# A change to a kernel

A Trainium2 kernel in raw Bass. Each change is traced through the code before it is run; then its result is given, and at the end why.

## The inputs

From the reference program:

~~~python
D_MODEL = 1024
BATCH = 1
SEQ = 512
DEPTH = 2
CHUNK = 64
N_MIXERS = 2
RWKV_HEAD = 64
RWKV_HEADS = D_MODEL // RWKV_HEAD
DECAY_LORA = 64
AAA_LORA = 64
MV_LORA = 32
GATE_LORA = 160
GN_EPS = 64e-5
CONV_WIDTH = 31
FFN_CONV_WIDTH = 3
D_FF = 2816
MEM_TOKENS = 256
XATTN_HEADS = 4
XATTN_HEAD_DIM = D_MODEL // XATTN_HEADS
NORM_EPS = 1e-6
LN_EPS = 1e-5
DEPTH_2 = 1
Q_BLOCK = 128
GLA_HEADS = 4
GLA_DK = 64
GLA_DV = 128
GLA_LOWRANK = 16
GLA_TAU = 16.0
FOX_HEADS = 8
FOX_HD = 64
CONV_W = 3
EPS = 1e-6
GLA_WIDTH = GLA_HEADS * GLA_DV
FOX_WIDTH = FOX_HEADS * FOX_HD
IN_SPLITS = (GLA_HEADS * GLA_DK, GLA_HEADS * GLA_DK, GLA_WIDTH, GLA_WIDTH, GLA_LOWRANK,
             FOX_WIDTH, FOX_WIDTH, FOX_WIDTH, FOX_HEADS, D_MODEL, D_MODEL)
IN_COLS = sum(IN_SPLITS)
IN_OFFSETS = tuple(int(v) for v in np.cumsum(IN_SPLITS)[:-1])
_drawn_inputs = setup_inputs
def setup_inputs(seed=0):
    out = dict(first_inputs(seed))
    for name, value in second_inputs(seed + 1).items():
        if name != "x":
            out[name + "_2"] = value
    return out
def setup_inputs(seed=0):
    import zlib
    import numpy as np
    out = dict(_drawn_inputs(seed))
    spreads = {}
    factors = {'mem_norm_g': 4.211,
     'norm_xattn_g': 6.365,
     'rwkv_w1': 2.908,
     'rwkv_w2': 2.832,
     'rwkv_ln_b': 3.326,
     'conv_b_in': 4.234,
     'conv_ln_b': 4.352,
     'conv_b_out': 2.736,
     'norm_mix_g_2': 3.566,
     'gla_alpha_b_2': 3.462,
     'gla_out_norm_g_2': 8.0,
     'fox_q_norm_g_2': 8.0,
     'fox_k_norm_g_2': 8.0,
     'gate_b_2': 3.801,
     'norm_ffn_g_2': 12.033,
     'conv_b_2': 16.646,
     'norm_final_g_2': 7.821}
    for name, (base, spread) in spreads.items():
        noise = np.random.default_rng([zlib.crc32(name.encode()), seed]).standard_normal(out[name].shape)
        drawn = base * np.exp(spread * noise) if base else spread * noise
        out[name] = __import__('jax').numpy.asarray(drawn.astype(out[name].dtype))
    for name, factor in factors.items():
        out[name] = (out[name] * factor).astype(out[name].dtype)
    return out
~~~

## The kernel

This version passes the check below. Parts that the changes do not touch are left out, as marked.

~~~python
from contextlib import ExitStack
import numpy as np
import concourse.bass as bass
from concourse import mybir
F32 = mybir.dt.float32
F32R = mybir.dt.float32r
ALU = mybir.AluOpType
ACT = mybir.ActivationFunctionType
AX = mybir.AxisListType
P = 128
D = 1024
KT = D // P
T = 512
# ... lines 14 to 18 left out
CH = 64
NCH = T // CH
CONVW = 31
# ... lines 22 to 92 left out
class Chain:
    def __init__(self, eng, sem):
        self.eng, self.sem, self.base, self.n, self.at = eng, sem, 0, 0, None
    def step(self, ins):
        ins.then_inc(self.sem, 1)
        self.n += 1
    def wait(self, back=0):
        v = self.base + self.n - back
        self.eng.wait_ge(self.sem, v if self.at is None else self.at + v)
    def enter(self, i, stride):
        self.base, self.n, self.at = self.base + self.n, 0, i * stride
    def leave(self, rounds, stride):
        assert self.n == stride, (self.n, stride)
        self.base, self.n, self.at = self.base + stride * rounds, 0, None
# ... lines 107 to 113 left out
    def norm(self, stage, split=True):
        n = KT if split else 0
        self.take(stage, sq=KT, rstd=1, split=n, val=n)
    def __call__(self, stage, what):
        return self.first[stage, what]
def build_program(nc, dram):
    plan = Plan()
# ... lines 121 to 132 left out
        plan.take(stage, tile=n)
# ... lines 134 to 173 left out
    with ctx:
# ... lines 175 to 177 left out
        def at(name, shape, dtype, offset):
            assert offset + size(shape) <= nc.sbuf_usable_end, (name, offset)
            return nc.alloc_sbuf_tensor_at(name, shape, dtype, offset=offset)
# ... lines 181 to 184 left out
        def sem(name):
            return ctx.enter_context(nc.semaphore(name))
# ... lines 187 to 192 left out
        acth = place("acth", [P, KT, T], F32R)
# ... lines 194 to 200 left out
        tmp = place("tmp", [P, 2, T])
        sq_at = cursor[0]
        sq = place("sq", [P, 2, T])
        rstd_at = cursor[0]
        rstd = place("rstd", [P, T])
        zone = cursor[0]
        ident, ones, blk64 = (common[:, j * P:(j + 1) * P] for j in range(3))
        b_eps, b_ln, b_gn, b_rn, b_q, b_eps2 = (eps[:, j:j + 1] for j in range(6))
        MU = {"r": 0, "w": 1, "k": 2, "v": 3, "a": 4, "g": 5}
# ... lines 210 to 215 left out
        seq = {n: place("seq_" + n, [P, 16, 4, CH]) for n in "wakr"}
        v_at = cursor[0]
        seq["v"] = place("seq_v", [P, 16, 4, CH])
        yx_at = cursor[0]
        mixl = {0: place("mixl", [P, KT, T], F32R), 1: actl}
        mixh = {0: at("mixh", [P, KT, T], F32R, v_at), 1: acth}
        bsel = at("bsel", [P, 4, P], F32, rstd_at)
        midh = at("midh", [P, T], F32R, sq_at)
        parts = at("parts", [P, KT, T], F32, v_at - 32768)
        gbuf = at("gbuf", [P, 2, T], F32, v_at - 16384)
        midl = at("midl", [P, T], F32R, sq_at + 2048)
        gmidh = place("gmidh", [P, 2, T], F32R)
        gmidl = place("gmidl", [P, 2, T], F32R)
        bonus = place("bonus", [8, 2, T])
        plast = place("plast", [P, 16, 4])
        selk = place("selk", [P, 4, 8])
        kk, cs = (at("prep_" + n, [P, 4, T], F32, xt_at + 8192 * j) for j, n in enumerate(("kk", "cs")))
        pp, pi, pt = (at("prep_" + n, [P, 2, T], F32, yx_at + 4096 * j) for j, n in enumerate(("pp", "pi", "pt")))
        room = [[act_at, act_at + 32768], [yx_at, yx_at + 16384], [xt_at, xt_at + 16384], [tmp_at, tmp_at + 10240]]
        def core(name, shape):
            r = next(r for r in room if r[0] + size(shape) <= r[1])
            r[0] += size(shape)
            return at("core_" + name, shape, F32, r[0] - size(shape))
# ... lines 239 to 245 left out
        c_core = core("consts", [P, CONST_COLS["c_core"]])
        BB, KB, VB = (core(n, [P, 4, P]) for n in ("bb", "kb", "vb"))
        XX, UU, SS = (core(n, [P, 4, P]) for n in ("x", "u", "s"))
        VT, AD, ND, T1, AO32, AO64 = (both(n, [P, 4, P]) for n in ("vt", "ad", "nd", "t1", "ao32", "ao64"))
        CC = both("c", [P, 4, CH])
# ... lines 251 to 258 stand in the diff
        vals = place("vals", [P, KT, MEM])
        vtok = place("vtok", [P, 2, D])
        delta1 = place("delta1", [P, 2, T])
        smax, snegm, ssum, srec = (place("soft_" + n, [P, 4, 4]) for n in ("max", "negm", "sum", "rec"))
        cursor[0] = zone + 32768
# ... lines 264 to 268 left out
        assert cursor[0] == yx_at
        cursor[0] = yx_at + 2048
# ... lines 271 to 273 left out
        headl = at("headl", [P, KT, T], F32R, zone + 32768)
        cursor[0] = zone
# ... lines 276 to 279 left out
        delta2 = at("delta2", [P, 2, T], F32, cu_at)
        acc_y, acc_x = (at("acc_" + n, [P, T], F32, cu_at + 8256 + 2048 * j) for j, n in enumerate("yx"))
        cursor[0] = zone + 49152
# ... lines 283 to 287 left out
        cursor[0] = zone + 24576
# ... lines 289 to 314 left out
        yh, yl = at("yh", [P, KT, T], F32R, zone), at("yl", [P, KT, T], F32R, zone + 16384)
        delta4 = at("delta4", [P, 2, T], F32, zone + 32768)
# ... lines 317 to 319 left out
        psum = ctx.enter_context(nc.psum_tensor("psum", [P, 8, T], F32))
        bank = [psum[:, i, :] for i in range(8)]
# ... lines 322 to 330 left out
        evacuated = sem("evacuated")
        omu_ready, h_ready, part_ready = sem("omu_ready"), sem("h_ready"), sem("part_ready")
        sq_ready, sq_used = sem("sq_ready"), sem("sq_used")
        rstd_ready = sem("rstd_ready")
        val_ready, hi_ready, lo_ready = sem("val_ready"), sem("hi_ready"), sem("lo_ready")
# ... lines 336 to 338 left out
        bsel_in, kss_ready, rn_ready, bsel_mm, kk_ready = (
            sem(n) for n in ("bsel_in", "kss_ready", "rn_ready", "bsel_mm", "kk_ready"))
        scan_ready, decay_ready = sem("scan_ready"), sem("decay_ready")
        bonus_mm = sem("bonus_mm")
        prep_done = sem("prep_done")
# ... lines 344 to 350 stand in the diff
        vt_mm, vt_ready = sem("vt_mm"), sem("vt_ready")
        sc_mm, smax_ready, p_exp, p_ready = sem("sc_mm"), sem("smax_ready"), sem("p_exp"), sem("p_ready")
        pt_mm, pt_v, pt_a = sem("pt_mm"), sem("pt_v"), sem("pt_a")
        conv_ready, gate_ready = sem("conv_ready"), sem("gate_ready")
        diag_ready, tap_mm, tap_ready = sem("diag_ready"), sem("tap_mm"), sem("tap_ready")
# ... lines 356 to 367 left out
        UC = SLOTS
        SC = 2
        def numbered(*names):
            return {n: 2 * j + 1 for j, n in enumerate(names)}
# ... lines 372 to 397 left out
        def _(pool):
            pool.sem_inc(split_done, UC)
            pool.memset(zero[:, :], 0.0).then_inc(zero_ready, 1)
            pool.wait_ge(zero_ready, 1)
            with pool.Fori(0, UNITS // SLOTS) as i:
                for s in range(SLOTS):
                    pool.wait_ge(units_used, i * SLOTS + s + 1)
                    pool.wait_ge(raw_in[s], i * 16 + 16)
                    pool.tensor_tensor(wh[:, s, :], raw[:, s, :],
                                       zero[:, :].to_broadcast([P, BLOCKS * P]), ALU.add).then_inc(split_hi, 1)
# ... lines 408 to 411 left out
        def _(pe):
            pe.sem_inc(units_used, UC)
            pe.sem_inc(sq_used, SC)
            pe.sem_inc(core_pe, NCPE)
            pe.sem_inc(bonus_mm, SC)
# ... lines 417 to 425 left out
            def part(stage, k):
                pe.wait_ge(lo_ready, plan(stage, "split") + k + 1 + SC)
# ... lines 428 to 627 left out
            def prepare(r, ahead, what, groups=(0, 1)):
# ... lines 629 to 631 left out
                for g in groups:
# ... lines 633 to 642 left out
                    for j, q in enumerate((2 * g, 2 * g + 1)):
# ... lines 644 to 663 left out
            for j in range(KT):
                u, t = UNIT0["g2"] + j // 4, plan("g2", "tile") + j
                part("gmid", 1)
                if j % 4 == 0:
                    split_unit(u)
                free_bank(t)
                for b in range(2):
# ... lines 671 to 696 stand in the diff
            def values_by_token(l):
                for mt in range(2):
                    for c in range(2):
                        for j in range(4):
                            ins = pe.transpose(bank[4 + 2 * mt + c][:, j * P:(j + 1) * P],
# ... lines 702 to 710 left out
            def attention(l):
# ... lines 712 to 718 left out
                dense(f"q{l}", f"norm_x{l}", acth, actl, units=4)
# ... lines 720 to 722 left out
                dense(f"q{l}", f"norm_x{l}", acth, actl, units=4, skip=4)
# ... lines 724 to 959 left out
        def _(act):
# ... lines 961 to 979 left out
            def mix_part(k, name):
                act.activation(parts[:, k, :], x(k), ACT.Identity,
                               scale=omu[:, bass.ds(k + MU[name] * KT, 1)]).then_inc(part_ready, 1)
            def high_part(stage, to, n=T, count=KT, before=None, then=None):
                g0, v0 = plan(stage, "split"), plan(stage, "val")
# ... lines 985 to 1005 left out
            def deltas(stage, buf, per, bias=None, skip=0, count=8):
                t0, x0 = plan(stage, "tile"), plan(stage, "x") + skip
                with act.Fori(0, count // 4) as i:
                    for s in range(4):
# ... lines 1010 to 1012 left out
                        act.activation(buf[:, s % 2, :], bank_of(t0 + s)[:, :], ACT.Identity,
                                       bias=bias(i * 4 + s) if bias else 0.0).then_inc(evacuated, 1)
            def deltas_normed(stage, buf, per, norm, gain=None, split=True, bias=None):
                t0, x0, sq0 = plan(stage, "tile"), plan(stage, "x"), plan(norm, "sq")
                g0, v0 = (plan(norm, "split"), plan(norm, "val")) if split else (0, 0)
                n = 2 if gain else 1
                with act.Fori(0, 2) as i:
                    for s in range(4):
# ... lines 1021 to 1023 left out
                        act.activation(buf[:, s % 2, :], bank_of(t0 + s)[:, :], ACT.Identity,
                                       bias=bias(i * 4 + s) if bias else 0.0).then_inc(evacuated, 1)
                        act.wait_ge(x_ready, i * 4 + (x0 + s + 1 + SC))
                        for j in range(n):
                            act.wait_ge(sq_used, i * (4 * n) + (sq0 + n * s + j + 1))
                            hold()
                            act.activation(sq[:, (n * s + j) % 2, :], x(i * 4 + s), ACT.Square,
                                           scale=pc(gain, i * 4 + s) if j else 1.0).then_inc(sq_ready, 1)
# ... lines 1032 to 1069 left out
            g0, v0 = plan("mixk", "split"), plan("mixk", "val")
            for n in range(4):
# ... lines 1072 to 1074 left out
                stage, bias, to, full = (("w2", "w0", "w", 2), ("a2", "a0", "a", 9))[n // 2]
                for j in range(4 * (n % 2), 4 * (n % 2) + 4):
# ... lines 1077 to 1080 left out
                    half, q = divmod(j, 4)
# ... lines 1082 to 1092 left out
            for s in range(4):
                for j in (2 * s, 2 * s + 1):
                    act.wait_ge(sq_used, plan("knorm", "sq") + j + 1)
                    act.activation(sq[:, j % 2, :].rearrange("p (c t) -> p c t", t=CH),
                                   seq["k"][:, 8 * (j // 4):8 * (j // 4) + 8, j % 4, :], ACT.Square,
                                   scale=pc("k_k", j)).then_inc(sq_ready, 1)
# ... lines 1099 to 1105 left out
            for p in range(4):
# ... lines 1107 to 1112 left out
                for j in (2 * p, 2 * p + 1):
# ... lines 1114 to 1117 left out
                    act.activation(w_, w_, ACT.Exp, scale=-RSQRT_E).then_inc(decay_ready, 1)
            act.wait_ge(prep_done, 4 + 1)
            act.dma_start(c_core[:, :], dram["c_core"]).then_inc(ccore_in, 16)
            act.sem_inc(core_a, NCA)
            def two(ap):
                return ap.rearrange("p (q t) -> p q t", q=2)
            def core_load(r, ahead):
# ... lines 1125 to 1133 left out
                act.activation(AR[c][:, :, P:192], seq["r"][:, it, :, :], ACT.Identity).then_inc(pro_a, 1)
# ... lines 1135 to 1145 left out
            def core_round(r, last=False):
# ... lines 1147 to 1181 left out
                for g in range(2):
                    pe_step("Y", g)
                    hold()
                    act.activation(seq["r"][:, index(r), 2 * g:2 * g + 2, :], two(bank[4 * g + 2][:, 0:P]),
# ... lines 1186 to 1200 left out
            act.dma_start(c_post[:, :, :], dram["c_post"].rearrange("p (k m) -> p k m", k=4)).then_inc(cpost_in, 16)
            for j in range(KT):
                if j % 4 == 3:
                    act.wait_ge(units_used, UNIT0["g2"] + j // 4 + 1 + UC)
                else:
                    act.wait_ge(tile_full, 16 + 3 * (j // 4) + j % 4)
# ... lines 1207 to 1233 stand in the diff
                rsqrt(stage, b_eps, MEM)
                high_part(stage, memh, MEM)
            deltas("o", delta0, 1, count=4)
            act.wait_ge(mem_in[0], 16)
            memory_norm(0)
            deltas("o", delta0, 1, skip=4, count=4)
            def evac(stage, to, func=ACT.Identity, n=T, count=None, skip=0, bias=None):
# ... lines 1241 to 1246 left out
            def stream_norm(l):
# ... lines 1248 to 1253 left out
                high_part(stage, acth)
# ... lines 1255 to 1265 left out
            def attention(l):
                def exps(h):
                    act.wait_ge(smax_ready, 4 * l + h + 1)
                    for tt in range(4):
                        ins = act.activation(prob[:, h % 2, tt, :],
                                             bank[4 + tt // 2][:, (tt % 2) * MEM:(tt % 2 + 1) * MEM], ACT.Exp,
                                             bias=snegm[:, h, tt:tt + 1], scale=1.0 / 16,
# ... lines 1273 to 1279 left out
                for h in range(4):
# ... lines 1281 to 1284 left out
                    for j in range(2 * h, 2 * h + 2):
# ... lines 1286 to 1288 left out
                        act.activation(tmp[:, (g0 + j) % 2, :], bank_of(t), ACT.Identity).then_inc(evacuated, 1)
                        act.wait_ge(evacuated, t + 1 + UC)
                        act.activation(headh[:, j, :], tmp[:, (g0 + j) % 2, :], ACT.Identity).then_inc(hi_ready, 1)
                deltas_normed(f"xo{l}", delta1, 1, f"norm_ffn{l}")
            def ffn(l):
                total_rms(f"norm_ffn{l}")
                up, c0 = f"up{l}", plan(f"up{l}", "conv")
                g0, v0 = plan(up, "split"), plan(up, "val")
                per = 2 if l < 2 else 1
                with act.Fori(0, FT // 2) as i:
# ... lines 1299 to 1302 left out
                    for s in range(2):
                        act.wait_ge(val_ready, i * 2 + (v0 + s + 1))
                        hold()
                        act.activation(hidh[:, i * 2 + s, :], tmp[:, (g0 + s) % 2, :],
                                       ACT.Identity).then_inc(hi_ready, 1)
# ... lines 1308 to 1311 left out
            def convolution():
                act.wait_ge(x_ready, plan("down0", "x") + KT + SC)
# ... lines 1314 to 1316 left out
                def gated(first, rounds):
                    u0, t0 = UNIT0["cin"] + 4 * first, plan("cin", "tile")
                    with act.Fori(0, rounds) as i:
                        for s in range(4):
# ... lines 1321 to 1323 left out
                            if s % 2:
                                ins = act.activation(glu[:, k, :], bank_of(t0 + s), ACT.Sigmoid,
                                                     bias=pc("conv_b_in", k + KT))
                            else:
                                ins = act.activation(gp[:, k, CONVW - 1:], bank_of(t0 + s), ACT.Identity,
                                                     bias=pc("conv_b_in", k))
# ... lines 1330 to 1334 left out
                def diagonals(k0):
                    for s in range(2):
                        for j in range(PETAPS):
                            ins = act.activation(diag[s][:, j, :], ident, ACT.Identity,
                                                 scale=pc("conv_dw", (k0 + s) * CONVW + j))
                        ins.then_inc(diag_ready, 1)
                def taps(k0):
                    for s in range(2):
                        act.wait_ge(tap_mm, k0 + s - 1)
                        act.activation(ub[:, k0 + s, :], bank[6 + s], ACT.Identity,
                                       bias=pc("conv_dw_b", k0 + s)).then_inc(tap_ready, 1)
# ... lines 1346 to 1359 left out
                with act.Fori(0, KT // 2) as i:
                    for s in range(2):
# ... lines 1362 to 1365 left out
                        chain.step(act.activation(tmp[:, (g0 + s) % 2, :], ub[:, i * 2 + s, :], ACT.Silu,
                                                  bias=pc("conv_ln_b", i * 2 + s)))
# ... lines 1368 to 1377 left out
            def hybrid():
# ... lines 1379 to 1417 left out
                def fox_rms(j):
# ... lines 1419 to 1423 left out
                    for s in range(2):
                        chain.wait(1 - s)
                        act.activation(frs[:, s, :], frs[:, s, :], ACT.Exp, bias=b_q if j < 4 else 0.0,
                                       scale=-0.5).then_inc(frs_ready, 1)
                def gla_square(h):
                    act.wait_ge(sq_used, plan("gla", "sq") + h + 1)
                    act.wait_ge(go_mm, h + 1)
                    act.activation(sq[:, h % 2, :], bank[6 + h % 2], ACT.Square).then_inc(sq_ready, 1)
                def gla_rms(h):
                    act.wait_ge(sq_used, plan("gla", "sq") + h + 1 + SC)
# ... lines 1434 to 1436 left out
                    chain.wait()
                    act.activation(frs[:, h % 2, :], frs[:, h % 2, :], ACT.Exp, scale=-0.5).then_inc(gla_scale, 1)
# ... lines 1439 to 1464 left out
                def fox_exps(h):
# ... lines 1466 to 1468 left out
                    for qt in range(4):
                        b, o = ((4, 0), (4, P), (5, 0), (6, 0))[qt]
                        n = (qt + 1) * P
                        ins = act.activation(fp[:, h % 2, FOX_OFF[qt]:FOX_OFF[qt] + n], bank[b][:, o:o + n], ACT.Exp,
                                             bias=fneg[:, h, qt:qt + 1], accum_out=fsum[:, h, qt:qt + 1])
# ... lines 1474 to 1477 left out
                for h in range(4):
                    act.activation(acth[:, h, :], gr[:, h, :], ACT.Identity).then_inc(hi_ready, 1)
                fox_exps(1)
                g0 = plan("fox", "split")
                for h in range(8):
# ... lines 1483 to 1490 left out
                    act.activation(tmp[r, (g0 + p) % 2, :], bank[3 + 4 * (h % 2)][r, :],
                                   ACT.Identity).then_inc(fo_a, 1)
                    if h % 2:
                        act.wait_ge(fo_a, h + 1)
                        act.activation(acth[:, 4 + p, :], tmp[:, (g0 + p) % 2, :], ACT.Identity).then_inc(hi_ready, 1)
                high_part("branch", yh)
                deltas_normed("out2", delta4, 1, "norm_ffn2")
            def last_norm():
                total_rms("last")
                for k in range(0, KT, 2):
                    act.wait_ge(x_ready, plan("last", "x") + k + 2 + SC)
# ... lines 1502 to 1510 left out
            ffn(2)
            last_norm()
        @block.vector
        def _(dve):
            dve.sem_inc(x_ready, SC)
            dve.sem_inc(lo_ready, SC)
            dve.sem_inc(prep_done, 1)
            dve.sem_inc(conv_ready, UC)
            dve.sem_inc(post_v, SC)
            chain = Chain(dve, dve_chain)
            mul, add, sub = ALU.mult, ALU.add, ALU.subtract
            def bank_of(t):
                return bank[t % 4]
            def lows(stage, h, l, i, n=T):
                g = plan(stage, "split")
                for s in range(2):
                    dve.wait_ge(hi_ready, i * 2 + (g + s + 1))
                    dve.tensor_tensor(l[:, i * 2 + s, 0:n], tmp[:, (g + s) % 2, 0:n],
                                      h[:, i * 2 + s, 0:n].bitcast(F32), sub).then_inc(lo_ready, 1)
            def normed(stage, source, gain, h=None, l=None, n=T):
                dve.wait_ge(rstd_ready, plan(stage, "rstd") + 1)
                with dve.Fori(0, KT // 2) as i:
                    for s in range(2):
                        dve.wait_ge(lo_ready, i * 2 + (plan(stage, "split") + s + 1))
                        dve.scalar_tensor_tensor(
                            out=tmp[:, (plan(stage, "split") + s) % 2, 0:n], in0=source(i * 2 + s),
                            scalar=gain(i * 2 + s), in1=rstd[:, 0:n], op0=mul, op1=mul).then_inc(val_ready, 1)
                    lows(stage, h or acth, l or actl, i, n)
            def residual(stage, buf, skip=0, count=KT):
                t0 = plan(stage, "tile") + skip
                with dve.Fori(0, count // 2) as i:
                    for s in range(2):
                        xk = xt[:, i * 2 + (skip + s), 1:T + 1]
                        dve.wait_ge(evacuated, i * 2 + (t0 + s + 1 + UC))
                        dve.tensor_tensor(xk, xk, buf[:, s, :], add).then_inc(x_ready, 1)
            def residual_normed(stage, buf, norm, gain, acc, col=0):
# ... lines 1547 to 1550 left out
                chain.wait()
                with dve.Fori(0, KT // 2) as i:
                    for s in range(2):
# ... lines 1554 to 1556 left out
                        dve.tensor_tensor(xk, xk, buf[:, s, :], add).then_inc(x_ready, 1)
                        dve.wait_ge(x_ready, i * 2 + (x0 + s + 1 + SC))
                        if gain:
                            dve.wait_ge(lo_ready, i * 2 + (g0 + s + 1))
                            dve.tensor_scalar(t_, xk, pc(gain[0], k + col), pc(gain[1], k) if n == 2 else None,
                                              mul, mul if n == 2 else ALU.bypass).then_inc(val_ready, 1)
                        for j, b in enumerate(acc):
                            dve.wait_ge(sq_ready, i * (2 * n) + (sq0 + n * s + j + 1))
                            dve.wait_ge(sq_used, i * (2 * n) + (sq0 + n * (s - 1) + j + 1 + SC))
                            dve.tensor_tensor(b[:, :], b[:, :], sq[:, (n * s + j) % 2, :], add).then_inc(sq_used, 1)
                        if gain:
                            dve.wait_ge(hi_ready, i * 2 + (g0 + s + 1))
                            dve.tensor_tensor(actl[:, k, :], t_, acth[:, k, :].bitcast(F32), sub).then_inc(lo_ready, 1)
# ... lines 1570 to 1575 left out
            dve.tensor_scalar(omu[:, 6 * KT:7 * KT], par[:, PCOL["k_a"]:PCOL["k_a"] + KT], -1.0, 1.0,
                              mul, add).then_inc(omu_ready, 1)
            chain.step(dve.memset(rstd[:, :], 0.0))
            chain.wait()
            for k in range(KT):
                dve.wait_ge(sq_ready, plan("norm0", "sq") + k + 1)
                dve.wait_ge(sq_used, plan("norm0", "sq") + k + SC)
                dve.tensor_tensor(rstd[:, :], rstd[:, :], sq[:, k % 2, :], add).then_inc(sq_used, 1)
# ... lines 1584 to 1590 left out
            def mix(m, name):
# ... lines 1592 to 1596 left out
                if name in "wagk":
                    with dve.Fori(0, KT // 2) as i:
                        for s in range(2):
# ... lines 1600 to 1602 left out
                            dve.scalar_tensor_tensor(out=tmp[:, (plan(stage, "split") + s) % 2, :], in0=xt[:, k, 0:T],
                                                     scalar=pc("mu", k + j * KT), in1=parts[:, k, :], op0=mul,
                                                     op1=add).then_inc(val_ready, 1)
                        lows(stage, mixh[m], mixl[m], i)
                    return
                with dve.Fori(0, KT // 2) as i:
                    chain.enter(i, 2)
                    for s in range(2):
                        k = i * 2 + s
                        dve.wait_ge(lo_ready, i * 2 + (plan(stage, "split") + s + 1))
                        chain.step(dve.tensor_scalar(tmp[:, (plan(stage, "split") + s) % 2, :],
                                                     xt[:, k, 1:T + 1],
                                                     omu[:, bass.ds(k + j * KT, 1)], None, mul))
                    for s in range(2):
                        k = i * 2 + s
                        t_ = tmp[:, (plan(stage, "split") + s) % 2, :]
                        chain.wait(1 - s)
                        dve.scalar_tensor_tensor(out=t_, in0=xt[:, k, 0:T], scalar=pc("mu", k + j * KT),
                                                 in1=t_, op0=mul, op1=add).then_inc(val_ready, 1)
# ... lines 1622 to 1627 left out
            dve.wait_ge(hi_ready, g + 1)
            dve.tensor_tensor(midl[:, :], tmp[:, g % 2, :], midh[:, :].bitcast(F32), sub).then_inc(lo_ready, 1)
            mix(1, "k")
            g = plan("gmid", "split")
            for j in range(2):
                dve.wait_ge(hi_ready, g + j + 1)
                dve.tensor_tensor(gmidl[:, j, :], gbuf[:, j, :], gmidh[:, j, :].bitcast(F32),
# ... lines 1635 to 1654 stand in the diff
                    chain.step(dve.tensor_scalar(chunks(pt[:, s, :]), A_, pc("k_a", k),
                                                 omu[:, k + 6 * KT:k + 6 * KT + 1], mul, add))
# ... lines 1657 to 1673 stand in the diff
                    W_, A_, K_, R_ = (seq_tile(n, half, q) for n in "wakr")
                    dve.wait_ge(decay_ready, k + 1)
                    chain.wait()
                    dve.tensor_tensor(R_, R_, chunks(pp[:, s, :]), mul)
                    dve.tensor_tensor(K_, K_, chunks(pi[:, s, :]), mul)
                    dve.tensor_tensor(A_, A_, chunks(pi[:, s, :]), mul)
                    dve.scalar_tensor_tensor(out=W_, in0=chunks(kk[:, k % 4, :]), scalar=-1.0, in1=W_,
                                             op0=mul, op1=mul)
# ... lines 1682 to 1687 stand in the diff
                if p < 3:
                    scans(p + 1)
                decays(p)
            dve.wait_ge(bonus_mm, KT + SC)
            dve.tensor_copy(bonus[0:8, :, :], psum[0:8, 6:8, :])
            dve.wait_ge(evacuated, plan("v", "tile") + 8 + UC)
# ... lines 1694 to 1699 left out
            dve.sem_inc(core_v, NCV)
# ... lines 1701 to 1704 left out
            def core_load(r, ahead):
# ... lines 1706 to 1709 left out
                for h in range(2):
                    p = slice(64 * h, 64 * h + 64)
                    dve.tensor_scalar(AR[c][p, :, p], seq["w"][p, it, :, :], 1.0, None, mul)
                    ins = dve.tensor_scalar(KB[p, :, p], seq["k"][p, it, :, :], 1.0, None, mul)
                ins.then_inc(pro_v, 1)
            def core_prepared(r, ahead, what, groups=(0, 1)):
                c = (parity(r) + ahead) % 2
                for g in groups:
                    b, q = bank[4 * g + 3], slice(2 * g, 2 * g + 2)
                    dve.wait_ge(pro_pe, count(r, NPPE, ahead * NPPE + PPE[what] + g))
                    if what == "AC":
# ... lines 1721 to 1723 left out
                        chain.wait()
                        dve.tensor_tensor(T1[c][:, q, :], ND[c][:, q, :], mask(ident, P), add).then_inc(pro_v, 1)
# ... lines 1726 to 1731 left out
            def core_round(r, last=False):
# ... lines 1733 to 1741 left out
                for g in range(2):
                    pe_step("M4", g)
                    act_done("M4", g)
                    dve.tensor_tensor(tt(g), two(bank[4 * g + n])[:, :, 0:P], T1[c][:, 2 * g:2 * g + 2, :],
                                      add).then_inc(core_v, 1)
                for g in range(2):
                    pe_step("M8", g)
                    act_done("M8", g)
                    dve.tensor_tensor(tt(g), two(bank[4 * g + c])[:, :, 0:P], tt(g), add).then_inc(core_v, 1)
# ... lines 1751 to 1754 left out
                for g in range(2):
                    pe_step("T4", g)
                    dve.tensor_tensor(tt(g), two(bank[4 * g + n][:, 0:256]), tt(g), add).then_inc(core_v, 1)
                more("AC", 1)
                more("N", 0)
                for g in range(2):
                    pe_step("TZ", g)
                    z = two(bank[4 * g + c])
                    dve.tensor_tensor(tt(g), z[:, :, 0:P], tt(g), add)
                    t_ = TZ[:, 2 * g:2 * g + 2, 0:P]
                    dve.tensor_tensor(t_, z[:, :, P:256], t_, add).then_inc(core_v, 1)
# ... lines 1766 to 1768 left out
                for g in range(2):
                    pe_step("T64", g)
                    dve.tensor_tensor(tt(g), two(bank[4 * g + c][:, 0:256]), tt(g), add).then_inc(core_v, 1)
                for g in range(2):
                    pe_step("Y", g)
                    s_ = SS[:, 2 * g:2 * g + 2, :]
                    chain.step(dve.tensor_tensor(s_, two(bank[4 * g + c][:, 0:256]), s_, add))
                    chain.wait()
# ... lines 1777 to 1781 left out
                core_prepared(0, 0, what)
            with dve.Fori(0, 7) as i:
                chain.enter(i, 8)
                core_round((i, 0))
                core_round((i, 1))
# ... lines 1787 to 1820 stand in the diff
                dve.wait_ge(mem_in[l], 16)
                normed(f"norm_mem{l}", lambda k: mem[:, k, :], lambda k: pc("mem_norm_g", k), memh, meml, MEM)
            residual("o", delta0, count=4)
            memory_norm(0)
            residual("o", delta0, skip=4, count=4)
            def attention(l):
                normed(f"norm_x{l}", x, lambda k: pc("norm_xattn_g", k + l * KT))
                def soft_max(h):
                    dve.wait_ge(sc_mm, 4 * l + h + 1)
                    chain.step(dve.tensor_reduce(smax[:, h, :], psum[:, 4:6, :].rearrange(
                        "p b (a m) -> p (b a) m", m=MEM), AX.X, ALU.max))
                    chain.wait()
                    dve.tensor_scalar(snegm[:, h, :], smax[:, h, :], -1.0 / 16, None, mul).then_inc(smax_ready, 1)
                def head_lows(h):
                    for j in range(2 * h, 2 * h + 2):
                        dve.wait_ge(hi_ready, g0 + j + 1)
                        dve.tensor_tensor(headl[:, j, :], tmp[:, (g0 + j) % 2, :], headh[:, j, :].bitcast(F32),
                                          sub).then_inc(lo_ready, 1)
# ... lines 1839 to 1841 left out
                for h in range(4):
# ... lines 1843 to 1845 left out
                    chain.wait()
# ... lines 1847 to 1857 left out
            def ffn(l):
# ... lines 1859 to 1861 left out
                g0, v0 = plan(f"up{l}", "split"), plan(f"up{l}", "val")
                dve.wait_ge(rstd_ready, plan(f"norm_ffn{l}", "rstd") + 1)
                def scaled(i, s):
# ... lines 1865 to 1867 left out
                    else:
                        dve.wait_ge(val_ready, i * 2 + (v0 - 1 + s // 2))
# ... lines 1870 to 1873 left out
                with dve.Fori(0, FT // 2) as i:
# ... lines 1875 to 1881 left out
                    for s in range(4):
                        col = (i * 2 + s // 2) * 3 + ((s % 2) * FT * 3 + l * 2 * FT * 3)
                        to = (cv if s % 2 else cg)[:, s // 2, :]
                        chain.wait(3)
                        chain.step(dve.scalar_tensor_tensor(out=to, in0=cu[:, s, 1:T + 1], scalar=pc("ffn_dw", col + 1),
                                                            in1=to, op0=mul, op1=add))
                    for s in range(4):
                        col = (i * 2 + s // 2) * 3 + ((s % 2) * FT * 3 + l * 2 * FT * 3)
                        to = (cv if s % 2 else cg)[:, s // 2, :]
                        chain.wait(3 - s)
                        dve.scalar_tensor_tensor(out=to, in0=cu[:, s, 0:T], scalar=pc("ffn_dw", col),
                                                 in1=to, op0=mul, op1=add).then_inc(conv_ready, 1)
                    for s in range(2):
# ... lines 1895 to 1897 left out
                        dve.tensor_tensor(tmp[:, (g0 + s) % 2, :], sg[:, s, :], cv[:, s, :], mul).then_inc(val_ready, 1)
                    lows(f"up{l}", hidh, hidl, i)
                    chain.leave(FT // 2, 8)
                if l == 1:
                    residual_normed("down1", delta2, "norm_h", ["final_norm_g", "norm_mix_g_2"], [acc_x, acc_y])
                    dve.wait_ge(sq_used, plan("norm_h", "sq") + 2 * KT + SC)
                    dve.scalar_tensor_tensor(out=acc_y[:, :], in0=acc_x[:, :], scalar=EPS, in1=acc_y[:, :],
                                             op0=mul, op1=add).then_inc(acc_ready, 1)
                else:
                    residual_normed("down0", delta2, "norm_conv", None, [rstd])
            def convolution():
                normed("norm_conv", x, lambda k: pc("norm_mix_g", k + KT))
                chain.step(dve.memset(gp[:, :, 0:CONVW - 1], 0.0))
                chain.wait()
# ... lines 1912 to 2105 left out
            def ffn2(scaled):
                t0, v0, g0 = plan("up2", "tile"), plan("up2", "val"), plan("up2", "split")
# ... lines 2108 to 2233 left out
~~~

## The check

Each version is built for the chip and then run in the instruction-level simulator with its race detector on. The run must end, and the outputs must be finite and agree with the reference within bounds. A version can fail by a data race, a semaphore race, a deadlock, NaN or inf, wrong values, a read of memory that it has not written, or a refusal by the build. The simulator fills memory that was never written with NaN and refuses most reads of bytes that still belong to an earlier tile. The race detector takes semaphore waits and drains, with what follows from them, as order. Queue order serves between TensorE's matmuls and transposes, except in the row-tile case below; on another engine it does not order a compute instruction's write after an earlier compute instruction's read, whatever the distance. It also counts as data races, when nothing orders them, two engines on one PSUM bank and 32-partition quadrant, reads included; two matmuls from different row tiles of one tiling mode into one bank and quadrant; and two Pool instructions in which different Q7 cores both read or both write the same 16 partitions, the cores being counted from each operand's start partition. A wait on an engine's compute instruction covers its earlier compute instructions. Most reads of SBUF or PSUM bytes last written under another tensor's name are refused, padding included.

## Change 1, to the kernel above

~~~diff
--- before.py
+++ after.py
@@ -251,8 +251,8 @@
         m_ac = c_core[:, 0:192]
         m_n16, m_a16, m_a32, m_a64 = (c_core[:, 192 + j * P:192 + (j + 1) * P] for j in range(4))
         c_post = at("c_post", [P, 4, P], F32, yx_at)
-        yc, bv = (at("post_" + n, [P, 4, T], F32, zone + 8192 * j) for j, n in enumerate(("yc", "bv")))
-        grs, delta0 = (at(n, [P, 2, T], F32, yx_at + 10240 + 4096 * j) for j, n in enumerate(("grs", "delta0")))
+        grs = at("grs", [P, KT, T], F32, zone)
+        delta0 = at("delta0", [P, 2, T], F32, yx_at + 10240)
         g_all = at("g_all", [P, KT, T], F32, zone + 16384)
         cursor[0] = zone
         keys = place("keys", [P, KT, MEM])
@@ -344,7 +344,8 @@
         core_clear = sem("core_clear")
         core_pe, core_v, core_a = sem("core_pe"), sem("core_v"), sem("core_a")
         pro_pe, pro_v, pro_a = sem("pro_pe"), sem("pro_v"), sem("pro_a")
-        mean_pe, var_pe, post_v, post_sq, post_a = (sem(n) for n in ("mean_pe", "var_pe", "post_v", "post_sq", "post_a"))
+        mean_pe, var_pe, post_v, post_sq, post_ln, post_a = (
+            sem(n) for n in ("mean_pe", "var_pe", "post_v", "post_sq", "post_ln", "post_a"))
         act_held, pe_held = sem("act_held"), sem("pe_held")
         out_in = sem("out_in")
         mem_in = [sem("mem_in0"), sem("mem_in1")]
@@ -671,26 +672,23 @@
                     mm_ = product(bank[t % 4][:, :], u % SLOTS, 2 * (j % 4) + b, gmidh[:, b, :], gmidl[:, b, :],
                                   b == 0, b == 1)
                 mm_.then_inc(units_used if j % 4 == 3 else tile_full, 1)
-            def means(k):
-                for s in range(2):
-                    if k:
-                        pe.wait_ge(post_v, k + s - 1 + SC)
-                    half, q = divmod(k + s, 4)
-                    pe.matmul(bank[s][:, :], blk64, seq["r"][:, 8 * half:8 * half + 8, q, :], start=True, stop=True)
-                    pe.matmul(bank[6 + s][:, :], c_post[0:8, q, :], bonus[0:8, half, :],
-                              start=True, stop=True).then_inc(mean_pe, 1)
             pe.wait_ge(cpost_in, 16)
             pe.wait_ge(evacuated, plan("g2", "tile") + 8 + UC)
-            means(0)
-            for k in range(0, KT, 2):
-                if k + 2 < KT:
-                    means(k + 2)
-                for s in range(2):
-                    pe.wait_ge(post_sq, k + s + 1)
-                    if k:
-                        pe.wait_ge(post_a, k + s - 1)
-                    pe.matmul(bank[4 + s][:, :], blk64, sq[:, s, :], start=True, stop=True).then_inc(var_pe, 1)
-            pe.wait_ge(post_a, KT)
+            for k in range(KT + 2):
+                if k < KT:
+                    half, q = divmod(k, 4)
+                    if k >= 2:
+                        pe.wait_ge(post_v, k - 1)
+                    pe.matmul(bank[k % 2][:, :], blk64, seq["r"][:, 8 * half:8 * half + 8, q, :], start=True, stop=True)
+                    pe.matmul(bank[6 + k % 2][:, :], c_post[0:8, q, :], bonus[0:8, half, :],
+                              start=True, stop=True).then_inc(mean_pe, 1)
+                if k >= 2:
+                    n = k - 2
+                    pe.wait_ge(post_sq, n + 1)
+                    if n >= 4:
+                        pe.wait_ge(post_ln, n - 3)
+                    pe.matmul(bank[2 + n % 4][:, :], blk64, sq[:, n % 2, :], start=True, stop=True).then_inc(var_pe, 1)
+            pe.wait_ge(post_ln, KT)
             dense("o", "post", acth, actl, units=4)
             norm_sum("norm_mem0", MEM)
             dense("o", "post", acth, actl, units=4, skip=4)
@@ -1207,27 +1205,26 @@
                 act.activation(g_all[:, j, :], bank_of(plan("g2", "tile") + j)[:, :],
                                ACT.Identity).then_inc(evacuated, 1)
             g0, v0 = plan("post", "split"), plan("post", "val")
-            def post_high(k):
-                for s in range(2):
-                    act.wait_ge(val_ready, v0 + k + s + 1)
-                    act.activation(acth[:, k + s, :], tmp[:, (g0 + s) % 2, :], ACT.Identity).then_inc(hi_ready, 1)
-            def post_square(k):
-                for s in range(2):
-                    act.wait_ge(post_v, k + s + 1 + SC)
-                    if k:
-                        act.wait_ge(var_pe, k + s - 1)
-                    act.activation(sq[:, s, :], yc[:, (k + s) % 4, :], ACT.Square).then_inc(post_sq, 1)
-            post_square(0)
-            for k in range(0, KT, 2):
-                if k + 2 < KT:
-                    post_square(k + 2)
-                for s in range(2):
-                    act.wait_ge(var_pe, k + s + 1)
-                    chain.step(act.activation(grs[:, s, :], bank[4 + s][:, :], ACT.Ln, bias=b_gn, scale=1.0 / CH))
-                for s in range(2):
-                    chain.wait(1 - s)
-                    act.activation(grs[:, s, :], grs[:, s, :], ACT.Exp, scale=-0.5).then_inc(post_a, 1)
-                post_high(k)
+            def post_ln_(k):
+                act.wait_ge(var_pe, k + 1)
+                act.activation(grs[:, k, :], bank[2 + k % 4][:, :], ACT.Ln, bias=b_gn, scale=1.0 / CH).then_inc(post_ln, 1)
+            for k in range(KT):
+                half, q = divmod(k, 4)
+                act.wait_ge(post_v, k + 1)
+                if k >= 2:
+                    act.wait_ge(var_pe, k - 1)
+                act.activation(sq[:, k % 2, :].rearrange("p (c t) -> p c t", t=CH),
+                               seq["r"][:, 8 * half:8 * half + 8, q, :], ACT.Square).then_inc(post_sq, 1)
+                if k >= 2:
+                    post_ln_(k - 2)
+            post_ln_(KT - 2)
+            post_ln_(KT - 1)
+            for k in range(KT):
+                act.wait_ge(post_ln, k + 1)
+                act.activation(grs[:, k, :], grs[:, k, :], ACT.Exp, scale=-0.5).then_inc(post_a, 1)
+            for k in range(KT):
+                act.wait_ge(val_ready, v0 + k + 1)
+                act.activation(acth[:, k, :], tmp[:, (g0 + k) % 2, :], ACT.Identity).then_inc(hi_ready, 1)
             def memory_norm(l):
                 stage = f"norm_mem{l}"
                 square(stage, lambda k: mem[:, k, :], MEM)
@@ -1635,20 +1632,26 @@
                                   sub).then_inc(lo_ready, 1)
             mix(0, "r")
             mix(1, "v")
-            dve.wait_ge(sq_used, plan("knorm", "sq") + KT + SC)
-            dve.tensor_scalar(bonus[0:8, :, :], psum[0:8, 4:6, :], 2.0 ** 20, 1e-24 * 2.0 ** 20, mul,
-                              ALU.max).then_inc(kss_ready, 1)
             def seq_tile(name, half, q):
                 return seq[name][:, 8 * half:8 * half + 8, q, :]
             def chunks(ap):
                 return ap.rearrange("p (c t) -> p c t", t=CH)
+            def cumulate(k):
+                half, q = divmod(k, 4)
+                c_, W_ = cs[:, k % 4, :], seq_tile("w", half, q)
+                for c in range(NCH):
+                    ins = dve.tensor_tensor_scan(c_[:, c * CH:(c + 1) * CH], ones[:, 0:CH],
+                                                 seq["w"][:, 8 * half + c, q, :], 0.0, mul, add)
+                chain.step(ins)
+                chain.wait()
+                chain.step(dve.tensor_tensor(W_, chunks(c_), W_, sub))
             def scans(p):
                 if p >= 2:
                     dve.wait_ge(prep_done, p)
                 for k in (2 * p, 2 * p + 1):
                     s, (half, q) = k % 2, divmod(k, 4)
                     W_, A_, K_, R_ = (seq_tile(n, half, q) for n in "wakr")
-                    k_, c_ = kk[:, k % 4, :], cs[:, k % 4, :]
+                    k_ = kk[:, k % 4, :]
                     dve.wait_ge(bsel_mm, k + 1)
                     dve.scalar_tensor_tensor(out=chunks(k_), in0=K_, scalar=pc("k_k", k), in1=chunks(bank[4 + s]),
                                              op0=mul, op1=mul).then_inc(kk_ready, 1)
@@ -1657,17 +1660,13 @@
                     chain.wait()
                     dve.wait_ge(kk_ready, k + 1)
                     chain.step(dve.tensor_tensor(K_, K_, chunks(pt[:, s, :]), mul))
-                    for c in range(NCH):
-                        ins = dve.tensor_tensor_scan(c_[:, c * CH:(c + 1) * CH], ones[:, 0:CH],
-                                                     seq["w"][:, 8 * half + c, q, :], 0.0, mul, add)
-                    chain.step(ins)
+                    if p >= 2:
+                        cumulate(k)
                     dve.wait_ge(bonus_mm, k + 1)
-                    chain.wait(1)
+                    chain.wait()
                     chain.step(dve.scalar_tensor_tensor(out=chunks(sq[:, s, :]), in0=R_, scalar=pc("r_k", k),
                                                         in1=K_, op0=mul, op1=mul))
-                    chain.step(dve.tensor_tensor(A_, chunks(k_), A_, mul))
-                    chain.wait(1)
-                    dve.tensor_tensor(W_, chunks(c_), W_, sub).then_inc(scan_ready, 1)
+                    dve.tensor_tensor(A_, chunks(k_), A_, mul).then_inc(scan_ready, 1)
             def decays(p):
                 for k in (2 * p, 2 * p + 1):
                     s, (half, q) = k % 2, divmod(k, 4)
@@ -1682,6 +1681,12 @@
                     ins = dve.tensor_scalar(plast[:, 8 * half:8 * half + 7, q],
                                             chunks(pp[:, s, :])[:, 0:7, CH - 1], 1.0, None, mul)
                 ins.then_inc(prep_done, 1)
+            dve.wait_ge(evacuated, plan("w2", "tile") + 8 + UC)
+            for k in range(4):
+                cumulate(k)
+            dve.wait_ge(sq_used, plan("knorm", "sq") + KT + SC)
+            dve.tensor_scalar(bonus[0:8, :, :], psum[0:8, 4:6, :], 2.0 ** 20, 1e-24 * 2.0 ** 20, mul,
+                              ALU.max).then_inc(kss_ready, 1)
             dve.wait_ge(evacuated, plan("r", "tile") + 8 + UC)
             scans(0)
             for p in range(4):
@@ -1787,34 +1792,28 @@
                 chain.leave(7, 8)
             core_round(14)
             core_round(15, last=True)
-            def post_center(k):
-                for s in range(2):
-                    half, q = divmod(k + s, 4)
-                    dve.wait_ge(mean_pe, k + s + 1)
-                    dve.scalar_tensor_tensor(out=chunks(yc[:, (k + s) % 4, :]), in0=chunks(bank[s]), scalar=-1.0 / CH,
-                                             in1=seq["r"][:, 8 * half:8 * half + 8, q, :], op0=mul, op1=add)
-                    dve.tensor_tensor(chunks(bv[:, (k + s) % 4, :]), chunks(bank[6 + s]),
-                                      seq["v"][:, 8 * half:8 * half + 8, q, :], mul).then_inc(post_v, 1)
+            for k in range(KT):
+                y_, v_ = (seq_tile(n, k // 4, k % 4) for n in "rv")
+                dve.wait_ge(mean_pe, k + 1)
+                dve.scalar_tensor_tensor(out=y_, in0=chunks(bank[k % 2]), scalar=-1.0 / CH, in1=y_, op0=mul, op1=add)
+                dve.tensor_tensor(v_, chunks(bank[6 + k % 2]), v_, mul).then_inc(post_v, 1)
             dve.wait_ge(evacuated, plan("g2", "tile") + 8 + UC)
-            post_center(0)
+            dve.wait_ge(post_v, KT)
             for k in range(0, KT, 2):
-                if k + 2 < KT:
-                    post_center(k + 2)
-                y_ = [yc[:, (k + s) % 4, :] for s in range(2)]
+                y_, v_ = ([seq_tile(n, k // 4, (k + s) % 4) for s in range(2)] for n in "rv")
                 for s in range(2):
                     dve.wait_ge(post_a, k + s + 1)
                     chain.step(dve.scalar_tensor_tensor(out=y_[s], in0=y_[s], scalar=pc("ln_g", k + s),
-                                                        in1=grs[:, s, :], op0=mul, op1=mul))
+                                                        in1=chunks(grs[:, k + s, :]), op0=mul, op1=mul))
                 for s in range(2):
                     chain.wait(1)
-                    dve.wait_ge(post_v, k + s + 1 + SC)
                     chain.step(dve.scalar_tensor_tensor(out=y_[s], in0=y_[s], scalar=pc("ln_b", k + s),
-                                                        in1=bv[:, (k + s) % 4, :], op0=add, op1=add))
+                                                        in1=v_[s], op0=add, op1=add))
                 for s in range(2):
                     chain.wait(1 - s)
                     dve.wait_ge(lo_ready, plan("post", "split") + k + s + 1)
-                    dve.tensor_tensor(tmp[:, (plan("post", "split") + s) % 2, :], y_[s],
-                                      g_all[:, k + s, :], mul).then_inc(val_ready, 1)
+                    dve.tensor_tensor(chunks(tmp[:, (plan("post", "split") + s) % 2, :]), y_[s],
+                                      chunks(g_all[:, k + s, :]), mul).then_inc(val_ready, 1)
                 lows("post", acth, actl, k // 2)
             dve.wait_ge(xagain_in, 16)
             def memory_norm(l):
~~~

### Trace

1. Hunks in order.
 - 251: `yc` and `bv` go; `grs` becomes [P, KT, T] at `zone`; `delta0` keeps `yx_at + 10240`.
 - 344: adds semaphore `post_ln`.
 - 671 (TensorE): `means` becomes one loop over `range(KT + 2)`; means in banks 0/1, bonus in 6/7, variances in 2 to 5; waits on `post_v`, `post_sq`, `post_ln`.
 - 1207 (ScalarE): squares read `seq["r"]`; Ln into `grs[:, k, :]`, then all Exps, then all high parts.
 - 1635, 1657, 1682 (VectorE): new `cumulate(k)`, run early for k = 0..3 after `evacuated` of `w2`, and inside `scans` for k = 4..7.
 - 1787 (VectorE): centering and bonus in place in `seq["r"]` and `seq["v"]`; the later steps read those and `grs`.

2. Space. `grs` is 8 * 512 * 4 = 16384 bytes, `zone` to `zone + 16384`, and `g_all` starts at `zone + 16384`. The old pair `yc`, `bv` filled exactly those 16384 bytes (two of 8192). `delta0` holds 4096 bytes at an unchanged offset. `grs` is written by Ln under its own name before Exp or VectorE reads it. No overlap and no growth.

3. PSUM banks after the change. Mean k goes to bank `k % 2`, bonus k to `6 + k % 2`, variance n to `2 + n % 4`. The start is held by `pe.wait_ge(evacuated, plan("g2", "tile") + 8 + UC)`, so banks 0 to 3 are free of the gate tiles. Variance n = 4 reuses bank 2 and waits `post_ln >= 1`, the Ln of n = 0; n = 7 waits `post_ln >= 4`, the Ln of n = 3. `post_ln` shows no preset in the printed lines and is a new name, so these counts are exact. The closing `pe.wait_ge(post_ln, KT)` frees banks 2 to 5 for what follows.

4. `cumulate` early. It writes `cs` at `xt_at + 8192`, over `xt`. Could `mix(1, "v")` still be reading `xt` on VectorE? Its last `scalar_tensor_tensor` increments `val_ready`, ScalarE makes the high part, and `lows` waits `hi_ready`. That wait passes only after those reads are complete, so the path through ScalarE orders them. The source `seq["w"]` is guarded by `dve.wait_ge(evacuated, plan("w2", "tile") + 8 + UC)`; the ScalarE lines that write it are left out, so whether the last write carries that increment is not decided here.

5. `cumulate` within itself. The scans write `c_`, the last is a `chain.step`, `chain.wait()` follows, then `W_ = c_ - W_`. The wait on the last scan covers the earlier seven. For k = 4 the slot is `cs[:, 0, :]`, and `scans(2)` first waits `prep_done >= 2`; with the preset 1 that means `decays(0)` is done, which had waited `decay_ready` for k = 0 and 1. `scan_ready` now rides on the `A_` product, issued after the `W_` write, and covers it. This part holds.

6. The `post_v` counts. The new waits are `pe.wait_ge(post_v, k - 1)`, `act.wait_ge(post_v, k + 1)` and `dve.wait_ge(post_v, KT)`. The removed waits all carried `+ SC`: `k + s - 1 + SC`, `k + s + 1 + SC`. Does the semaphore still start at SC? The VectorE block opens with `dve.sem_inc(post_v, SC)`, with `SC = 2`. No hunk touches it: the hunk at 1207 ends with an offset of -3, and the next, 1635 to 1632, begins at -3, so nothing between them changed. After n centerings `post_v` is therefore n + 2.

7. ScalarE, first trips. For k = 0 it waits `post_v >= 1`, met by the preset 2 before any centering. It reads `seq["r"][:, 0:8, 0, :]` for the Square. VectorE writes the same bytes in `dve.scalar_tensor_tensor(out=y_, ... in1=y_)`, after `mean_pe >= 1`. Does anything else order the two? TensorE issues mean 0 after `evacuated` reaches the last g2 tile, which ScalarE itself posts just before the Square. So VectorE waits on an event ahead of the Square in ScalarE's queue, not on the Square. Nothing on VectorE waits for `post_sq` either before that write, and nothing on ScalarE waits for mean 0. The read and the write are unordered both ways.

8. Middle and last trips. k = 1 waits `post_v >= 2`, again met by the preset. k = 2 waits 3, which is one centering (k = 0), where k = 2 needs 5. k = 7 waits 8, which is six centerings, where ten is needed. The `var_pe >= k - 1` wait gives TensorE progress on variance k - 2, which follows mean k in TensorE's queue. That does not show that VectorE centered tile k. So every square lags its producer by two.

9. TensorE against VectorE. For k = 2 the wait is `post_v >= 1`, already true. Mean 2 goes to bank 0 and bonus 2 to bank 6, while VectorE may be reading mean 0 and bonus 0 there. In the loop, mean 2 comes before variance 0, and so even `post_sq >= 1` does not stand in front of it. The Trainium skill's page on PSUM says two engines on one bank and quadrant at once raise a collision error, which the hardware neither arbitrates nor stalls. For k = 3 the wait is 2, the preset again. For k = 7 it is 6, four centerings, where tile 5 needs six. So this is a second unordered pair, on PSUM.

10. VectorE's `dve.wait_ge(post_v, KT)` asks 8 and so means six centerings. Tiles 6 and 7 are used at the end of the loop. Before that, `post_a` waits chain back through `post_ln`, `var_pe` and `post_sq`, but by step 8 those do not prove tile 7 was centered. This is a weaker hole of the same origin.

11. Could a hang come first? Every faulty wait is too low, so none can block. ScalarE squares k, then Ln of k - 2; TensorE variance n needs `post_sq >= n + 1`, which ScalarE posts without waiting on Ln n. The high parts need `val_ready`, which needs `post_a`, and all Exps precede them. VectorE waits `lo_ready` from earlier lows only. No cycle.

12. Remaining operands. The VectorE in-place ops take one PSUM input each (`bank[k % 2]` or `bank[6 + k % 2]`) and one from SBUF, which is legal. The Square writes 512 elements through a rearranged view. A semaphore race is not the shape here: `post_v` is incremented on VectorE only.

13. Weighing. The preset of 2 left in `dve.sem_inc(post_v, SC)` makes the new bare counts two short. The first fault met is on every schedule: ScalarE's Square of `seq["r"]` tile 0 against VectorE's in-place centering, then means 2 and 3 over banks 0, 1, 6 and 7. Wrong values would also follow from uncentered squares, but the race detector sees the unordered accesses first. The forecast is a data race.

Verdict before the run: it fails with a data race (chance of passing: 3 in 100).

### Result

The version failed with a data race.

~~~text
PsumBankConflict: PSUM bank conflict (core 0): DVE READ(psum) and the earlier PE WRITE(psum) both use PSUM bank 0, partitions 0-31, and nothing orders them: the earlier instruction is PE instruction #2590 and engine DVE is only synchronized with PE instructions through #2587.
Prior Instruction I-2024 :  PE Matmult wait:S[post_v]>=1 out=[dt.float32@psum_set:[[4096, 128], [1, 512]]] in=[dt.float32@seq_r_66_set+128:[[4096, 128], [256, 8], [1, 64]], dt.float32@common_56_set+256:[[384, 128], [1, 128]]] start_tensor_calc=True stop_tensor_calc=True tile_size=(128, 128) tile_position=(0, 0) 
Current Instruction I-12915 : DVE TensorScalarPtr wait:S[mean_pe]>=1 out=[dt.float32@seq_r_66_set:[[4096, 128], [256, 8], [1, 64]]] in=[dt.float32@psum_set:[[4096, 128], [1, 512]], -0.015625, dt.float32@seq_r_66_set:[[4096, 128], [256, 8], [1, 64]]] op0=AluOpType.mult reverse0=False op1=AluOpType.add reverse1=False apply_transpose=False is_tensor_scalar_addr=False is_scalar_tensor_tensor=True is_tensor_tensor_scan=False negate_second_output=False 
~~~

## Trying a fix

Step 9 found this. PE #2590 is mean 2 (`seq_r` offset 128, q = 2, `post_v`>=1), and DVE reads mean 0 in bank 0, synchronized through #2587, bonus 0. The bare counts need `post_v` to start at zero; dropping its preset mends steps 7, 8 and 10 too.

~~~diff
--- before.py
+++ after.py
@@ -1514,5 +1514,4 @@
             dve.sem_inc(prep_done, 1)
             dve.sem_inc(conv_ready, UC)
-            dve.sem_inc(post_v, SC)
             chain = Chain(dve, dve_chain)
             mul, add, sub = ALU.mult, ALU.add, ALU.subtract
~~~

From zero, TensorE's k - 1 means tile k - 2 was centered, ScalarE's k + 1 means tile k, and VectorE's KT means all. Means 0 and 1 need no `post_v`, so raising the waits by two blocks nothing. One risk remains: `delta0` did move, from `yx_at + 14336` to `yx_at + 10240`, contrary to step 2, and left-out placements could lie there. The old `grs` occupied those bytes, so a clash is unlikely. Chance of passing: 87 in 100.

The patched version passed the check.

The run confirms that TensorE and ScalarE now wait for real centerings and that `delta0` at its new place raises no complaint; the patched version was not run on a chip. The patch cures the fault and keeps every part of the change. Adding `+ SC` to the three bare waits, with the preset kept, would serve as well. The forecast's doubt about `delta0` was a guess at left-out placements.

## Why change 1 failed

A wait for at least a count proves the event it stands for only if its number includes what the semaphore starts with. That rule follows from the code's own counts. The other rule, that two engines on one bank and quadrant need an order, is in the check, and the Trainium skill's PSUM page agrees.

Before the change `pe.wait_ge(post_v, k + s - 1 + SC)` carried the offset. A chip would be exposed too: the PSUM page says such a collision is not arbitrated, raises an error and mostly gives colliding readers wrong data; how often the accesses would overlap is not run.

The trace in hindsight. Step 6 decided the case by setting the preset against the bare waits, and step 9 names the reported pair. Step 13 is false in its ranking: "The first fault met is on every schedule: ScalarE's Square". The message reports VectorE's read of bank 0 against TensorE's mean 2 first. Step 7's unordered Square and the two-short waits of steps 8 and 10 come from the same preset, and the patched version has none of them. Steps 3, 7, 8 and 9 recount correctly.

Step 1's "`delta0` keeps `yx_at + 10240`" and step 2's "unchanged offset" are false: in the old line `yx_at + 10240 + 4096 * j` gave `delta0` j = 1, so it stood at `yx_at + 14336`, as the try's forecast noticed. Step 10's "weaker hole" is false too: its wait is two short, but tiles 6 and 7 are first used in the trip k = 6, and `chain.wait(1)` in the trip k = 0 already waits on a VectorE instruction issued after all eight centerings, which by the check's rule covers them.

Step 4 rests partly on left-out lines: the writers of `seq["w"]` and the end of `mix(1, "v")`. The passing run settles for the checker the doubts on `cumulate`, the enlarged `grs`, the moved `delta0` and the variance banks.

To carry over. When a change rewrites the waits on a semaphore that starts with a preset, check that the preset and the offset in every wait are dropped or kept together, and recount the first waits with the real starting value.
